# A change to a kernel

A Trainium2 kernel in Tile. Each change is traced through the code before it is run; then its result is given, and at the end why.

## The inputs

From the reference program:

~~~python
D_MODEL = 1024
BATCH = 1
SEQ = 256
DEPTH = 1
GRID_W = 64
CTX_LEN = 256
HEAD_DIM = 64
N_Q_HEADS = 8
N_KV_HEADS = 2
Q_GROUP = N_Q_HEADS // N_KV_HEADS
ATT_Q_W = N_Q_HEADS * HEAD_DIM
ATT_KV_W = N_KV_HEADS * HEAD_DIM
Q_BLOCK = 128
ROPE_THETA = 10000.0
ROPE_AXIS_DIM = HEAD_DIM // 2
HY_W = D_MODEL // 4
HY_ORDER = 2
HY_SHORT = 3
HY_BANDS = 16
HY_EMB = 2 * HY_BANDS + 1
HY_FFN = 64
HY_DECAY_TARGET = 1e-2
HY_DECAY_SHORT_PCT = 0.3
HY_DECAY_LONG_PCT = 1.5
FN_GROUPS = 4
FN_GROUP_W = D_MODEL // 16
FN_W = FN_GROUPS * FN_GROUP_W
MIX_W = ATT_Q_W + HY_W + FN_W
N_BRANCH = 3
OFF_Q = 0
OFF_K = OFF_Q + ATT_Q_W
OFF_V = OFF_K + ATT_KV_W
OFF_HY = OFF_V + ATT_KV_W
OFF_FN = OFF_HY + (HY_ORDER + 1) * HY_W
OFF_GATE = OFF_FN + FN_W
IN_W = OFF_GATE + N_BRANCH * D_MODEL
N_EXPERTS = 16
EXPERT_FF = 2 * D_MODEL
CAPACITY_FACTOR = 2
EPS = 1e-6
DEPTH_2 = 2
PLE_DIM = 256
D_MIX = D_MODEL
MLA_HEADS = 8
MLA_NOPE = 64
MLA_ROPE = 32
MLA_V = 64
Q_LORA = 256
KV_LORA = 128
def setup_inputs(seed=0):
    out = dict(first_inputs(seed))
    for name, value in second_inputs(seed + 1).items():
        if name != "x":
            out[name + "_2"] = value
    return out
def setup_inputs(seed=0):
    import zlib
    import numpy as np
    out = dict(_drawn_inputs(seed))
    spreads = {}
    factors = {'norm1_g': 5.089,
     'norm2_g': 5.782,
     'q_gain': 8.0,
     'k_gain': 8.0,
     'hy_short_b': 6.568,
     'hy_f_b1': 5.246,
     'hy_f_b2': 4.217,
     'hy_f_freq': 8.0,
     'q_norm_2': 7.341,
     'kv_norm_2': 3.752,
     'group_out_norm_2': 3.273}
    for name, (base, spread) in spreads.items():
        noise = np.random.default_rng([zlib.crc32(name.encode()), seed]).standard_normal(out[name].shape)
        drawn = base * np.exp(spread * noise) if base else spread * noise
        out[name] = jnp.asarray(drawn.astype(out[name].dtype))
    for name, factor in factors.items():
        out[name] = (out[name] * factor).astype(out[name].dtype)
    return out
~~~

## The kernel

This version passes the check below. Parts that the changes do not touch are left out, as marked.

~~~python
import math
from contextlib import ExitStack, nullcontext
import numpy as np
import concourse.bass as bass
import concourse.tile as tile
from concourse import mybir
from concourse._compat import with_exitstack
from concourse.masks import make_identity
F32 = mybir.dt.float32
F32R = mybir.dt.float32r
I32 = mybir.dt.int32
AF = mybir.ActivationFunctionType
OP = mybir.AluOpType
AX = mybir.AxisListType
PSUM = bass.MemoryType.PSUM
D = 1024
S = 256
KD = D // 128
EPS = 1e-6
NE = 16
# ... lines 21 to 28 left out
def _constants():
# ... lines 30 to 32 left out
    inv = 10000.0 ** (-np.arange(0, 32, 2, dtype=f64) / 32)
    ang = np.concatenate([(t // 64)[:, None] * inv, (t % 64)[:, None] * inv], axis=1)
# ... lines 35 to 52 left out
    fi[:, 0] = nyq
    frn = fr.copy()
    frn[:, 0] = nyq
    c["k_dft"] = np.concatenate([fr, fi, fi0[:, :128], frn[:, :128]], axis=1)
    gr, gi = 2.0 * fr.T / 512, 2.0 * fi0.T / 512
    gr[0] = 1.0 / 512
    gi[0] = nyq / 512
    c["k_idft"] = np.concatenate([gr, gi], axis=0)
    w = np.arange(64, dtype=f64)
    aw = 2.0 * math.pi * np.mod(np.outer(w, w), 64) / 64
    bd = np.zeros((128, 256))
    for g in range(2):
        bd[64 * g:64 * g + 64, 64 * g:64 * g + 64] = np.cos(aw)
        bd[64 * g:64 * g + 64, 128 + 64 * g:128 + 64 * g + 64] = np.sin(aw)
    c["k_bd"] = bd
    an = 2.0 * math.pi * np.mod(np.outer(t, t), 256) / 256
    c["k_cs"] = np.concatenate([np.cos(an) / 128, -np.sin(an) / 128], axis=1)
    d = t[:, None] - t[None, :]
    c["k_caus"] = np.where(d >= 0, 0.0, NEG)
    n = ((d >= 0) & (d <= 128)).astype(f64)
    n += (d >= 0) & (np.mod(d, 4) == 0) & (d <= 512)
    n += (d >= 0) & (np.mod(d, 16) == 0) & (d <= 2048)
    c["k_lnn"] = np.where(n > 0, 8.0 * np.log(np.maximum(n, 1.0)), NEG)
    inv_m = 10000.0 ** (-np.arange(0, 32, 2, dtype=f64) / 32)
    inv_d = 10000.0 ** (-np.arange(0, 64, 2, dtype=f64) / 64)
    c["k_inv"] = np.concatenate([inv_m, inv_d])[None, :]
    return {k: np.ascontiguousarray(v, dtype=np.float32) for k, v in c.items()}
def _split_2pi():
    rest, parts = 2.0 * math.pi, []
    for _ in range(3):
        e = math.floor(math.log2(rest))
        q = 2.0 ** (e - 10)
        p = math.floor(rest / q) * q
        parts.append(p)
        rest -= p
    parts.append(rest)
    return parts
class Builder:
    def __init__(self, ctx, tc, A, out, dbg=None, upto=99):
        self.ctx, self.tc, self.nc, self.A, self.out = ctx, tc, tc.nc, A, out
        self.dbg = dbg or (lambda *a: None)
        self.upto = upto
    def bcast_rows(self, ap_row, n):
        return bass.AP(tensor=ap_row.tensor, offset=ap_row.offset, ap=[[0, 128], [1, n]])
    def ring_tile(self):
        self.nload += 1
        n = self.nload % self.nring
        return self.ring[:, 2048 * n:2048 * n + 2048]
# ... lines 101 to 107 stand in the diff
                self.round = list(self.eslots)
            pool, tag, n, size = self.round.pop(0)
# ... lines 110 to 116 stand in the diff
            if opened:
                (src, key), i, opened = opened, 1, None
            else:
                opened = src, key = blocks.pop(0)
                i = 0
            self.nc.sync.dma_start(t[:, :2048], src[:, i])
            yield key, i, t[:, :2048]
    def shift(self, stack, n, side=None):
        kw = {"side": side} if side else {}
        stack.enter_context(self.tc.tile_pool(name="shift", bufs=1, **kw)).tile([128, n], F32, name="shift")
    def slot(self, i, nm, dt=F32):
        return self.M.tile([128, 2048], dt, name=nm, tag="x%d" % i)
    def mark(self, name):
        self.dbg("mark:" + name, None)
    def load(self, view, src):
        t = self.ring_tile()
        n = 1
        for x in view:
            n *= x
        v = t[:, :n]
        if len(view) == 2:
            v = v.rearrange("p (a b) -> p a b", a=view[0])
        self.nc.sync.dma_start(v, src)
        return v
    def load_cols(self, w, c0, n=256):
        return self.load([KD, n], w[:, c0:c0 + n].rearrange("(k p) n -> p k n", p=128))
    def load_rows(self, w, r0):
        return self.load([2, D], w[r0:r0 + 256, :].rearrange("(a p) n -> p a n", p=128))
    def mm3(self, out, lw, rw, start, stop, skip=False):
        mm = self.nc.tensor.matmul
        mm(out, lw[0], rw[0], start=start, stop=False, skip_group_check=skip)
        mm(out, lw[0], rw[1], start=False, stop=False, skip_group_check=skip)
        mm(out, lw[1], rw[0], start=False, stop=stop, skip_group_check=skip)
    def rstd(self, pool, ss, n, width, tag="rs"):
        nc = self.nc
        r = pool.tile([128, n], F32, name=tag, tag=tag)
        nc.scalar.activation(r, ss, AF.Sqrt, bias=self.eps, scale=1.0 / width)
        nc.vector.reciprocal(r, r)
        return r
    def sumsq(self, pool, junk, src, n_out=1, tag="ss"):
        nc = self.nc
        s = pool.tile([128, 1], F32, name=tag, tag=tag)
        nc.scalar.activation(junk, src, AF.Square, accum_out=s)
        return s
    def sin_reduced(self, pool, r, x, shape, tag):
        nc = self.nc
        k = pool.tile(shape, F32, name=tag, tag=tag)
        big = 1.5 * 2.0 ** 23
# ... lines 165 to 171 left out
    def run(self):
        nc, tc, ctx, A = self.nc, self.tc, self.ctx, self.A
        self.nload, self.nring = -1, RING_FIRST
        self.ring = ctx.enter_context(tc.tile_pool(name="ring", bufs=1)).tile([128, 2048 * RING], F32, name="wt")
        P = self.P = ctx.enter_context(tc.tile_pool(name="persist", bufs=1))
# ... lines 177 to 182 left out
        self.pw_dram = nc.dram_tensor("ple_scratch", (2, S, D), F32).ap()
        self.x1 = P.tile([128, 2, D], F32, name="x1")
        ab = self.ab = ExitStack()
        self.M = ctx.enter_context(tc.tile_pool(name="moe_in", bufs=1, side="right"))
        self.back = self.M.tile([128, 4, 256], F32, name="back")
        self.g2b = self.M.tile([128, D], F32, name="g2b")
        with ExitStack() as st:
            self.first_mixer(st)
        self.G = ctx.enter_context(tc.tile_pool(name="gains", bufs=1))
        self.pgu = ctx.enter_context(tc.tile_pool(name="c_gu", bufs=2, space=PSUM))
        self.pac = ctx.enter_context(tc.tile_pool(name="c_acc", bufs=2, space=PSUM))
        self.ptr = ctx.enter_context(tc.tile_pool(name="c_tr", bufs=2, space=PSUM))
        if self.upto >= 2:
            with ExitStack() as st:
                self.moe(st)
        ab.close()
        if self.upto < 3:
            return
        with ExitStack() as st:
            self.second(st)
    def first_mixer(self, st):
        nc, tc, A = self.nc, self.tc, self.A
        P, M, ident = self.P, self.M, self.ident
        L = st.enter_context(tc.tile_pool(name="a_long", bufs=1))
        WS = ExitStack()
        self.shift(WS, 56)
        self.ws = [(WS.enter_context(tc.tile_pool(name="a_ws", bufs=3)), 3)]
        self.nws = -1
        SX = ExitStack()
        LX = SX.enter_context(tc.tile_pool(name="a_tok", bufs=1, side="right"))
        S2 = ExitStack()
        L2 = S2.enter_context(tc.tile_pool(name="a_mid", bufs=1))
        pp = st.enter_context(tc.tile_pool(name="a_po", bufs=1, space=PSUM))
        pt = st.enter_context(tc.tile_pool(name="a_pt", bufs=2, space=PSUM))
        pm = st.enter_context(tc.tile_pool(name="a_ps", bufs=5, space=PSUM))
        T = nc.tensor.transpose
        mm = nc.tensor.matmul
        def mps(name="mm"):
            return pm.tile([128, 512], F32, name=name, tag="mm")
# ... lines 222 to 232 left out
        at = _ROWS[1]
        nc.sync.dma_start(rows[:_ROWS[0]], A["rows"])
        E = st.enter_context(ExitStack())
        E2 = E.enter_context(tc.tile_pool(name="a_ctx", bufs=1))
        EA = E.enter_context(ExitStack())
        E1 = EA.enter_context(tc.tile_pool(name="a_early", bufs=1))
# ... lines 239 to 260 left out
        g1b = self.back.rearrange("p a b -> p (a b)")
        g2b = self.g2b
        mod_ps = {}
        def mod_step(g, k):
            if k == 0:
                mod_ps[g] = mps("mod")
            ps = mod_ps[g]
            w = self.load([2048], A["w_mod"][0, k * 128:(k + 1) * 128, g * 2048:(g + 1) * 2048])
            for j in range(4):
                last = mm(ps[32 * j:32 * j + 32, :], cst[:, k].rearrange("p a b -> p (a b)"),
                          w[:, 512 * j:512 * j + 512], start=(k == 0), stop=(k == KD - 1), skip_group_check=True)
# ... lines 272 to 274 left out
        def mod_finish(g):
            ps = mod_ps[g]
            sb = L.tile([128, 512], F32, name="modsb", tag="modsb")
            nc.vector.tensor_copy(sb, ps)
# ... lines 279 to 286 left out
            if g > 0:
                j0, gb = (0, g1b) if g == 1 else (2, g2b)
                for c in range(2):
                    pb = mps()
                    mm(pb, ident[:, 32 * (j0 + c):32 * (j0 + c) + 1].to_broadcast([128, 128]), sb, start=True, stop=True)
                    nc.vector.tensor_tensor(gb[:, 512 * c:512 * c + 512], pb, gb[:, 512 * c:512 * c + 512], op=OP.add)
        def norm_T(src, dst, scaled):
            for h in range(2):
                xn = scaled(h)
                s = self.sumsq(L, xn, src[:, h])
                r = self.rstd(L, s, 1, D)
# ... lines 298 to 304 left out
        def affine(i, src, hi, lo):
            for k in range(KD):
                sc, sh = aff[:, k, i:i + 1], modc[:, k, i:i + 1]
                nc.scalar.activation(hi[:, k], src[:, k], AF.Identity, bias=sh, scale=sc)
                nc.vector.tensor_scalar(src[:, k], src[:, k], sc, sh, op0=OP.mult, op1=OP.add)
                if k % 2:
                    ks = slice(k - 1, k + 1)
# ... lines 312 to 314 left out
        norm_T(x, xT, lambda h: E1.tile([128, D], F32, name="xn", tag="xn"))
# ... lines 316 to 335 left out
        wq_raw = [self.load_cols(w_in, 256 * i) for i in range(2)]
# ... lines 337 to 343 left out
        cx = E2.tile([128, 2, D], F32, name="cx", tag="c0")
        for h in range(2):
            nc.sync.dma_start(cx[:, h], csrc[:, h])
        nc.sync.dma_start(g1b, self.bcast_rows(A["b_mod"][0, 2048:3072], D))
        nc.sync.dma_start(g2b, self.bcast_rows(A["b_mod"][0, 5120:6144], D))
# ... lines 349 to 351 left out
        for i in range(2):
            p = mps()
            mm(p[:64, :256], wl, rhs, start=True, stop=True)
# ... lines 355 to 362 left out
        for h in range(2):
            for d in range(2):
                p = mps()
                mm(p, hf[:, 1, 128 * h:128 * h + 128], w3[:, 512 * d:512 * d + 512], start=True, stop=True)
# ... lines 367 to 373 left out
        for i, (dst, tab, c0, pmi) in enumerate(((spA[:, 0], dft, 0, 0), (spA[:, 1], dft, 128, 0), (spB[:, 0], dftn, 0, 1),
                                                 (spB[:, 1], dft, 384, 1), (spD, dftn, 128, 0))):
            p = mps()
            with tc.issue_after(mod_last.ins) if i > 1 else nullcontext():
                for h in range(2):
                    mm(p, tab[:, h, c0:c0 + 128], fpm[:, h, pmi], start=(h == 0), stop=(h == 1))
# ... lines 380 to 385 left out
        for j in range(4):
            mm(p[:, j:j + 1], hsum[:, 128 * j:128 * j + 128], self.ones[:, :1], start=True, stop=True)
        hinv = L2.tile([128, 4], F32, name="hinv")
        nc.vector.reciprocal(hinv, p[:, :4])
# ... lines 390 to 401 left out
        EA.close()
        def by_k(w):
            return [self.wsplit(w[:, 4 * i:4 * i + 4], (4, 256), off=32) for i in range(2)]
        def tok_major(out, src, h, pieces):
            hs = slice(128 * h, 128 * h + 128)
            for k in range(KD):
                w2 = pieces[k // 4]
# ... lines 409 to 420 left out
        HN = st.enter_context(ExitStack())
        H1 = HN.enter_context(tc.tile_pool(name="a_heads", bufs=1))
# ... lines 423 to 453 left out
        for i in range(2):
            pieces = by_k(wq_raw[i])
            for j in range(2):
                for h in range(2):
                    hs = slice(128 * h, 128 * h + 128)
                    for k in range(4 * j, 4 * j + 4):
                        self.mm3(pq[h][:, 256 * i:256 * i + 256], (xh[:, k, hs], xl[:, k, hs]),
                                 (pieces[j][0][:, k % 4], pieces[j][1][:, k % 4]), k == 0, k == KD - 1, skip=True)
        for h in range(2):
            n = head_norm(pq[h].rearrange("p (g d) -> p g d", g=8), 8)
            o = rope(n, 8, h, 0)
            hs = slice(128 * h, 128 * h + 128)
# ... lines 466 to 475 left out
        cn = E2.tile([128, 2, D], F32, name="cn", tag="c1")
# ... lines 477 to 481 left out
        pieces = by_k(self.load_cols(w_in, 512))
        for src, isx in (((xh, xl), True), ((ch, cl), False)):
            for h in range(2):
                p = mps()
                tok_major(p[:, :256], src, h, pieces)
# ... lines 487 to 498 left out
                bs = slice(128 * b, 128 * b + 128)
# ... lines 500 to 502 left out
        HN.close()
        E.close()
        self.dbg("vv", vv)
        self.mark("hyc")
        LB = st.enter_context(ExitStack())
        B = LB.enter_context(tc.tile_pool(name="a_late", bufs=1))
        BX = SX.enter_context(tc.tile_pool(name="a_branch", bufs=1, side="right"))
# ... lines 510 to 513 left out
        for i in range(3):
            hyu = B.tile([128, 2, 258], F32, name="hyu", tag="hyu", bufs=1)
            nc.gpsimd.memset(hyu, 0.0)
            feat_major(self.load_cols(w_in, 768 + 256 * i),
# ... lines 518 to 525 left out
        feat_major(self.load_cols(w_in, 1536), lambda p: nc.scalar.activation(fu, p, AF.Copy))
        bh = BX.tile([128, KD, 256], F32R, name="bh")
        bl = BX.tile([128, KD, 256], F32R, name="bl")
        def split_to(k0, k1, src, cols_=slice(None)):
# ... lines 530 to 532 left out
        def gate(c, br):
            g_ = BX.tile([128, 2, 256], F32, name="gate", tag="gate", bufs=4)
            feat_major(self.load_cols(w_in, 1792 + 1024 * br + 256 * c),
# ... lines 536 to 539 left out
        def att_scores(n):
            h, i = divmod(n, 4)
            at_e[n] = []
            for g in range(2):
                p = mps()
                q = qs[:, 4 * g + i, 128 * h:128 * h + 128]
                mm(p, q, kh[:, g], start=True, stop=False)
                mm(p, q, kl[:, g], start=False, stop=True)
# ... lines 548 to 552 left out
                nc.scalar.activation(e, p, AF.Exp, bias=m, scale=0.125, accum_out=s)
                nc.vector.reciprocal(s, s)
                nc.vector.tensor_scalar(e, e, s, None, op0=OP.mult)
                at_e[n].append(e)
        def att_values(n):
# ... lines 558 to 567 left out
            for b in range(4):
                for g in range(2):
                    mm(po[64 * g:64 * g + 64, 128 * i:128 * i + 128], vv[:, b, g], PT[:, n % 2, b, g],
                       start=(b == 0), stop=(b == 3), skip_group_check=True)
            if i == 3:
                split_to(0, 4, po.rearrange("p (i n) -> p i n", i=4), slice(128 * h, 128 * h + 128))
        z = u[:, 0:2]
        hz = {}
        def hy_forward(o):
# ... lines 577 to 583 left out
            for f in range(2):
                p = mps()
                for ri in range(2):
                    for h in range(2):
                        c0 = 256 * ri + 128 * f
                        mm(p[:, 256 * ri:256 * ri + 256], dft[:, h, c0:c0 + 128], zt[:, h], start=(h == 0), stop=(h == 1))
# ... lines 590 to 598 left out
        def hy_inverse(o):
            zs = hz[o]
            p = mps()
            for c in range(2):
                for f in range(4):
                    mm(p[:, 256 * c:256 * c + 256], zs[:, f, 128 * c:128 * c + 128], idft[:, f], start=(f == 0), stop=(f == 3))
# ... lines 605 to 611 left out
        def fourier():
            fv = B.tile([128, 2, 2, 256], F32, name="fv", tag="t4k")
            for c in range(2):
                p = mps()
                for h in range(2):
                    mm(p[:, 256 * h:256 * h + 256], fu[:, c, 128 * h:128 * h + 128], bd, start=True, stop=True)
                nc.scalar.activation(fv[:, :, c], p.rearrange("p (h n) -> p h n", h=2), AF.Copy)
            p = mps()
            for c in range(2):
                for i in range(4):
                    h, ri = i // 2, i % 2
                    mm(p[:, 256 * c:256 * c + 256], fv[:, h, c, 128 * ri:128 * ri + 128], cs[:, h, ri], start=(i == 0), stop=(i == 3))
            split_to(6, 8, p.rearrange("p (c n) -> p c n", c=2))
        gates0 = []
        def fill_gate():
            gates0.append(gate(0, len(gates0)))
# ... lines 628 to 641 left out
        LB.close()
        S2.close()
        WS.close()
        B = st.enter_context(tc.tile_pool(name="a_router", bufs=1))
        RS = ExitStack()
        RT = RS.enter_context(tc.tile_pool(name="a_route", bufs=1))
        WS = ExitStack()
        self.ws = [(WS.enter_context(tc.tile_pool(name="a_ws2", bufs=3)), 3)]
        wb = A["w_branch"][0]
        mT = [self.slot(a, "mT%d" % a, F32R).rearrange("p (k n) -> p k n", k=KD) for a in range(2)]
        for c in range(4):
            self.mark("branch%d" % c)
            gts = gates0
            if c:
                gts = []
                for br in range(3):
                    gts.append(gate(c, br))
# ... lines 659 to 661 left out
            for g in range(2):
                src = bass.AP(tensor=wb.tensor, offset=wb.offset + g * 256 * D + 256 * c, ap=[[D, 64], [64 * D, 4], [1, 256]])
# ... lines 664 to 681 left out
        SX.close()
# ... lines 683 to 685 left out
        WX = ExitStack()
        self.ws.append((WX.enter_context(tc.tile_pool(name="a_ws3", bufs=3, side="right")), 3))
# ... lines 688 to 693 left out
        for k in range(KD):
            mm(p[:, :16], modc[:, 24 + k, 0:1].to_broadcast([128, 128]), wr[:, k], start=(k == 0), stop=(k == KD - 1))
        lgc = B.tile([128, 16], F32, name="lgc")
        nc.vector.tensor_copy(lgc, p[:, :16])
        both = B.tile([128, 2, 8], F32, name="both")
# ... lines 699 to 701 left out
        for i in range(2):
            for b in range(2):
                mm(p[64 * b:64 * b + 64, 8 * i:8 * i + 8], ident.rearrange("p (q i) -> p i q", i=2)[:, i], both[:, :, b::2],
                   start=True, stop=True, skip_group_check=True)
# ... lines 706 to 711 left out
        acc = [[mps("wo") for c in range(2)] for h in range(2)]
        def out_mms(k, h):
            hs = slice(128 * h, 128 * h + 128)
            for c in range(2):
                cs_ = slice(512 * c, 512 * c + 512)
                self.mm3(acc[h][c], (mT[0][:, k, hs], mT[1][:, k, hs]), (wo[k][0][:, cs_], wo[k][1][:, cs_]), k == 0, k == KD - 1)
        def router(h):
            hs = slice(128 * h, 128 * h + 128)
            xt = RT.tile([128, KD, 128], F32, name="xt", tag="xt", bufs=2)
            for c in range(2):
                sl = slice(512 * c, 512 * c + 512)
                t = RT.tile([128, 512], F32, name="yt", tag="yt", bufs=2)
                nc.vector.tensor_tensor(t, acc[h][c], g1b[:, sl], op=OP.mult)
# ... lines 725 to 731 left out
            junk = RT.tile([128, D], F32, name="sqj", tag="xt", bufs=2)
            nc.scalar.activation(junk, x[:, h], AF.Square, accum_out=s)
            r = rr[h] = B.tile([128, 1], F32, name="rr", tag="rr", bufs=2)
            nc.scalar.activation(r, s, AF.Sqrt, bias=self.eps, scale=1.0 / D)
            nc.vector.reciprocal(r, r)
            p = tps()
            for k in range(KD):
                mm(p[:16, :128], wra[:, k], xt[:, k], start=(k == 0), stop=(k == KD - 1))
# ... lines 740 to 748 left out
            nc.scalar.activation(affw[:, h], lg, AF.Exp, bias=m, scale=1.0, accum_out=s)
            nc.vector.reciprocal(s, s)
# ... lines 751 to 767 left out
        WX.close()
        WS.close()
        RS.close()
        first = list(self.eslots)
        self.open_wide("ring_last", WIDE_LAST, 2)
        self.ga = ExitStack()
        once = self.ga.enter_context(tc.tile_pool(name="ring_once", bufs=1, side="right"))
        self.round = first + [(once, "wp", 1, 2)] + self.eslots[len(first):]
        GA = self.ga.enter_context(tc.tile_pool(name="gather", bufs=1, side="right"))
# ... lines 777 to 805 left out
        for es in (slice(0, 4), slice(4, 16)):
# ... lines 807 to 815 left out
    def gather(self, e0, e1, ps):
        nc = self.nc
        mm = nc.tensor.matmul
        n = 32 * (e1 - e0)
        for k in range(KD):
            p = ps()[:, :n]
            a, i = divmod(k, 2)
            ks = slice(256 * a + i, 256 * a + 256, 2)
            for h in range(2):
                mm(p, self.x1[:, h, ks], self.ohr[:, h, e0:e1].rearrange("p e s -> p (e s)"), start=(h == 0), stop=(h == 1))
            dst, sc, sh = self.xg[k][:, 32 * e0:32 * e1], self.gaff[:, 0, k:k + 1], self.gaff[:, 1, k:k + 1]
            if k % 2:
                nc.scalar.activation(dst, p, AF.Identity, bias=sh, scale=sc)
            else:
                nc.vector.tensor_scalar(dst, p, sc, sh, op0=OP.mult, op1=OP.add)
    def moe(self, st):
        nc, tc, A = self.nc, self.tc, self.A
        P, M, ident = self.P, self.M, self.ident
        T = nc.tensor.transpose
        mm = nc.tensor.matmul
        xg, back = self.xg, self.back
        acc_ = [self.accps() for h in range(2)]
        acc = [[acc_[h][:, 512 * c:512 * c + 512] for c in range(2)] for h in range(2)]
        def gate_up(e):
            pga = self.gups()
            pup = self.gups()
            blocks = [(A[nm][0, e, 256 * a:256 * a + 256, :].rearrange("(p i) n -> p i n", i=2), (g, a))
                      for a in range(4) for g, nm in enumerate(("w_gate", "w_up"))]
            done = [0, 0]
            for (g, a), i, w in self.stream(blocks):
                done[g] += 1
                with self.tc.high_priority() if e == 0 and sum(done) <= 8 else nullcontext():
                    for j in range(4):
                        mm((pga, pup)[g][32 * j:32 * j + 32, :], xg[2 * a + i][:, 32 * e:32 * e + 32], w[:, 512 * j:512 * j + 512],
                           start=(done[g] == 1), stop=(done[g] == KD), skip_group_check=True)
            return pga, pup
        gu = gate_up(0)
        self.gather(4, NE, self.trps)
        W2 = ExitStack()
        ohw = W2.enter_context(tc.tile_pool(name="b_back", bufs=1)).tile([128, 2, 16, 32], F32, name="ohw")
        for h in range(2):
            nc.vector.tensor_tensor(ohw[:, h], self.oh[:, h], self.gw[:, h, :, None].to_broadcast([128, 16, 32]), op=OP.mult)
        for g in range(4):
            p = self.trps()
            for h in range(2):
                T(p[:, 128 * h:128 * h + 128], ohw[:, h, 4 * g:4 * g + 4].rearrange("p e s -> p (e s)"), ident)
            nc.scalar.activation(back[:, g], p[:, :256], AF.Copy)
        W2.close()
        self.ga.close()
        W = st.enter_context(tc.tile_pool(name="b_work", bufs=2))
        tables = self.second_tables(W)
        y4 = None
        for e in range(NE):
            g, r = divmod(e, 4)
            pga, pup = gu if e == 0 else gate_up(e)
            a = W.tile([128, 512], F32, name="a")
            silu = nc.scalar.activation(a, pga, AF.Silu)
            if e == NE - 1:
                warm = self.G.tile([128, 1], F32, name="warm")
                with tc.issue_after(silu.ins):
                    nc.scalar.activation(warm, self.eps, AF.Sqrt)
            mul = nc.vector.tensor_tensor(a, a, pup, op=OP.mult)
            if e == 2:
                with tc.issue_after(silu.ins), tc.issue_after(mul.ins):
                    tables()
            p = self.trps()
            av = a.rearrange("p (q b) -> p b q", b=4)
            for b in range(4):
                T(p[:, 128 * b:128 * b + 128], av[:, b], ident)
            aT = W.tile([128, 4, 128], F32, name="aT")
            nc.vector.tensor_copy(aT, p.rearrange("p (b n) -> p b n", b=4))
# ... lines 887 to 916 stand in the diff
                nc.vector.tensor_tensor(x2, x2, acc[h][c], op=OP.add)
                junk = W.tile([128, 512], F32, name="a")
                nc.scalar.activation(junk, x2, AF.Square, scale=D ** -0.5, accum_out=ms[:, 0, c:c + 1])
                nc.vector.tensor_tensor(hv[:, sl], x2, self.fg[:, sl], op=OP.mult)
                nc.scalar.activation(hv[:, sl], hv[:, sl], AF.Square, scale=D ** -0.5, accum_out=ms[:, 1, c:c + 1])
                nc.vector.tensor_tensor(xn[:, sl], x2, self.fgg[:, sl], op=OP.mult)
# ... lines 923 to 930 stand in the diff
            nc.vector.scalar_tensor_tensor(self.h[:, h], self.h[:, h], m[:, 3:4], self.fg, op0=OP.mult, op1=OP.mult)
        self.dbg("h0", self.h)
    def second_tables(self, W):
        nc, A, C = self.nc, self.A, self.G
        pi = W.tile([128, 2], I32, name="pi", bufs=1)
        nc.gpsimd.dma_start(pi, A["positions_2"][0].rearrange("(h p) -> p h", p=128))
        iv = W.tile([128, 48], F32, name="iv", bufs=1)
        nc.gpsimd.dma_start(iv, self.bcast_rows(A["k_inv"][0], 48))
        grow = W.tile([128, 128], F32, name="grow", bufs=1)
        nc.vector.memset(grow, 0.0)
        nc.gpsimd.dma_start(grow[:16], A["group_out_norm_2"].rearrange("l (r p) -> (l r) p", p=128))
        rows = W.tile([2, D], F32, name="grows", bufs=1)
        for i, row in enumerate((A["final_g"], A["norm_gains_2"][0, 0])):
            nc.gpsimd.dma_start(rows[i:i + 1], row.rearrange("(a n) -> a n", a=1))
        def rest():
            pf = W.tile([128, 2], F32, name="pf", bufs=1)
            nc.vector.tensor_copy(pf, pi)
            ang = W.tile([128, 2, 48], F32, name="ang", bufs=1)
            for h in range(2):
                nc.vector.tensor_scalar(ang[:, h], iv, pf[:, h:h + 1], None, op0=OP.mult)
            red = W.tile([128, 96], F32, name="cred", bufs=1)
            self.sin_reduced(W, red, ang.rearrange("p h n -> p (h n)"), [128, 96], "credk")
            hp = W.tile([128, 1], F32, name="hp", bufs=1)
            nc.vector.memset(hp, math.pi / 2)
            sn = W.tile([128, 2, 48], F32, name="sn", bufs=1)
            cn = W.tile([128, 2, 48], F32, name="cn", bufs=1)
            nc.scalar.activation(sn.rearrange("p h n -> p (h n)"), red, AF.Sin)
            nc.scalar.activation(red, red, AF.Abs)
            nc.scalar.activation(cn.rearrange("p h n -> p (h n)"), red, AF.Sin, bias=hp, scale=-1.0)
            self.rc, self.rs = {}, {}
            for nm, o, n in (("m", 0, 16), ("d", 16, 32)):
                tcs = C.tile([128, 2, 2, n], F32, name="rc" + nm)
                tsn = C.tile([128, 2, 2, n], F32, name="rs" + nm)
                for b in range(2):
                    nc.vector.tensor_copy(tcs[:, :, b], cn[:, :, o:o + n])
                    nc.vector.tensor_scalar(tsn[:, :, b], sn[:, :, o:o + n], -1.0 if b == 0 else 1.0, None, op0=OP.mult)
                self.rc[nm], self.rs[nm] = tcs, tsn
            p = self.trps()
            nc.tensor.transpose(p[:, :128], grow, self.ident)
            self.gcol = C.tile([128, 16], F32, name="gcol")
            nc.vector.tensor_copy(self.gcol, p[:, :16])
            self.eps2 = C.tile([128, 1], F32, name="eps2")
            nc.vector.memset(self.eps2, EPS * EPS)
            self.eps4 = C.tile([128, 1], F32, name="eps4")
            nc.vector.memset(self.eps4, 4.0 * EPS)
            self.fg, self.g0 = [C.tile([128, D], F32, name="gain", tag="gain", bufs=2) for _ in range(2)]
            for i, t in enumerate((self.fg, self.g0)):
# ... lines 978 to 981 left out
            self.fgg = W.tile([128, D], F32, name="fgg", bufs=1)
            nc.vector.tensor_tensor(self.fgg, self.fg, self.g0, op=OP.mult)
        return rest
    def gain(self, row):
        t = self.G.tile([128, D], F32, name="gain", tag="gain", bufs=2)
        self.nc.gpsimd.dma_start(t, self.bcast_rows(row, D))
        return t
    def second(self, st):
        nc, tc, A = self.nc, self.tc, self.A
        self.nload, self.nring = -1, RING
        C = self.C = st.enter_context(tc.tile_pool(name="c_long", bufs=1))
        self.shift(st, 16, "right")
        self.ws = [(st.enter_context(tc.tile_pool(name="c_ws", bufs=4, side="right")), 4)]
        self.nws = -1
        self.ws.append((st.enter_context(tc.tile_pool(name="c_ws2", bufs=2, side="right")), 2))
# ... lines 997 to 999 left out
        for nm, src in (("m", "k_caus"), ("d", "k_lnn")):
# ... lines 1001 to 1013 left out
    def open_ws(self):
        self.more_ws = ExitStack()
        self.ws.append((self.more_ws.enter_context(self.tc.tile_pool(name="c_ws3", bufs=2, side="right")), 2))
    def close_ws(self):
        self.ws.pop()
        self.more_ws.close()
    def trps(self):
        return self.ptr.tile([128, 512], F32, name="tr", tag="tr")
    def accps(self):
        return self.pac.tile([128, D], F32, name="acc", tag="acc")
    def gups(self):
        return self.pgu.tile([128, 512], F32, name="gu", tag="gu")
    def wide(self):
        self.nwide += 1
        pool, tag = self.wides[self.nwide % len(self.wides)]
        return pool.tile([128, D], F32, name="nt", tag=tag, bufs=3 if tag == "nt" else 1)
    def wsplit(self, src, shape, n=D, off=0):
# ... lines 1031 to 1033 left out
        for pool, c in self.ws:
            if i < c:
                break
            i -= c
        hi = pool.tile([128, D + 64], F32R, name="wh", tag="wh")[:, off:off + n]
        lo = pool.tile([128, D + 64], F32R, name="wl", tag="wl")[:, off:off + n]
# ... lines 1040 to 1043 left out
        nc.vector.tensor_tensor(lo, src, hi.bitcast(F32), op=OP.subtract)
        return hi, lo
    def by_k(self, w):
        return [self.wsplit(w[:, 4 * i:4 * i + 4], (4, 256)) for i in range(2)]
    def tok_major(self, out, h, pieces):
        hs = slice(128 * h, 128 * h + 128)
        for k in range(KD):
            w2 = pieces[k // 4]
            self.mm3(out, (self.hh[:, k, hs], self.hl[:, k, hs]), (w2[0][:, k % 4], w2[1][:, k % 4]), k == 0, k == KD - 1, skip=True)
    def norm_rstd(self, src, junk, width, half=False):
        nc = self.nc
        s = self.G.tile([128, 1], F32, name="ns", tag="ns", bufs=4)
        nc.scalar.activation(junk, src, AF.Square, accum_out=s)
        r = self.G.tile([128, 1], F32, name="nr", tag="nr", bufs=4)
        if half:
            nc.scalar.activation(r, s, AF.Sqrt, bias=self.eps4, scale=4.0 / width)
        else:
            nc.scalar.activation(r, s, AF.Sqrt, bias=self.eps, scale=1.0 / width)
        nc.vector.reciprocal(r, r)
        return r
    def pre_norm_half(self, h, g):
        nc = self.nc
        r = self.norm_rstd(self.h[:, h], self.wide(), D)
# ... lines 1067 to 1069 left out
    def to_operand(self, h, xn, r):
        nc = self.nc
        for q in range(2):
            sl = slice(512 * q, 512 * q + 512)
# ... lines 1074 to 1078 left out
            dst = (slice(None), slice(4 * q, 4 * q + 4), slice(128 * h, 128 * h + 128))
            nc.scalar.activation(self.hh[dst], pv, AF.Copy)
            nc.vector.tensor_tensor(self.hl[dst], pv, self.hh[dst].bitcast(F32), op=OP.subtract)
    def between(self, l, n, half, nxt, gate=None, g=None):
# ... lines 1083 to 1085 left out
        def step(h, src):
# ... lines 1087 to 1090 left out
            r = self.norm_rstd(src, self.wide() if junk is None else junk, D, half)
# ... lines 1092 to 1099 left out
    def rows_linear(self, w, nk, lhs, step, tail=None):
        acc, ws = {}, {}
        def tile_k(k):
            if k % 2 == 0:
                ws["raw"] = self.load_rows(w, 128 * k)
            ws[k] = self.wsplit(ws["raw"][:, k % 2], None, off=32)
        def mms(k, h, cols=(0, 1)):
            if h not in acc:
                acc[h] = [self.gups(), self.gups()] if h and tail else self.accps()
            hs = slice(128 * h, 128 * h + 128)
            for c in cols:
                cs = slice(512 * c, 512 * c + 512)
                self.mm3(acc[h][c] if h and tail else acc[h][:, cs], (lhs[0][:, k, hs], lhs[1][:, k, hs]), (ws[k][0][:, cs], ws[k][1][:, cs]),
                         k == 0, k == nk - 1)
        self.nws = 7 - (nk - 8) % 8
        for k in range(nk):
            tile_k(k)
            mms(k, 0)
            if k < nk - 8:
                mms(k, 1)
        step(0, acc[0])
        self.mark("rows1")
        for cols in ((0,), (1,)) if tail else ((0, 1),):
            for k in range(nk - 8, nk):
                mms(k, 1, cols)
        if tail:
            tail(0, acc[1][0])
            tail(1, acc[1][1])
        else:
            step(1, acc[1])
    def ffn(self, l, i):
        nc, A = self.nc, self.A
        hh, hl = self.hh, self.hl
        self.mark("ffn")
        wgt, wup = A["ffn_gate_2"][l, i], A["ffn_up_2"][l, i]
        with ExitStack() as FS:
            self.shift(FS, 48)
            F = FS.enter_context(self.tc.tile_pool(name="c_act", bufs=1))
            NF = DFF // 128
            ah = F.tile([128, NF, 256], F32R, name="ah")
            al = F.tile([128, NF, 256], F32R, name="al")
            def act(p):
                self.nfs += 1
                s = self.M.tile([128, 256], F32, name="fs", tag=("back", "g2b")[self.nfs % 2])
                nc.scalar.activation(s, p[:, 0:256], AF.Silu)
                nc.vector.tensor_tensor(s, s, p[:, 256:512], op=OP.mult)
                return s
            def put(dst, src):
                nc.scalar.activation(ah[dst], src, AF.Copy)
                nc.vector.tensor_tensor(al[dst], src, ah[dst].bitcast(F32), op=OP.subtract)
            self.nws = -1
            pieces = []
# ... lines 1152 to 1158 stand in the diff
                    s = act(p)
                    p2 = self.trps()
                    for b in range(2):
# ... lines 1162 to 1167 stand in the diff
                wu = self.load_cols(wup, 256 * c)
                for b in range(2):
                    p = self.gups()
                    for gi, w in ((0, wg), (1, wu)):
                        w2 = self.wsplit(w[:, :, 128 * b:128 * b + 128], (KD, 128), off=32)
                        for k in range(KD):
                            self.mm3(p[:, 256 * gi:256 * gi + 256], (w2[0][:, k], w2[1][:, k]), (hh[:, k], hl[:, k]),
                                     k == 0, k == KD - 1, skip=True)
                    put((slice(None), 2 * c + b), act(p))
            self.mark("down")
            step = self.between(l, 4 * i + 1, True, (l, 2) if i == 0 else (l, 6))
            self.rows_linear(A["ffn_down_2"][l, i], NF, (ah, al), step)
    def embed(self, l, Q):
        nc, A = self.nc, self.A
        pp = Q.tile([128, 2, 256], F32, name="pp")
        nc.gpsimd.dma_start(pp, A["p_2"][l, 0].rearrange("(h p) d -> p h d", p=128))
        w = self.load_rows(A["w_ple_2"][l], 0)
        pT = Q.tile([128, 2, 2, 128], F32, name="pT")
        p = self.trps()
        for h in range(2):
            for k in range(2):
                nc.tensor.transpose(p[:, 256 * h + 128 * k:256 * h + 128 * k + 128], pp[:, h, 128 * k:128 * k + 128], self.ident)
        nc.scalar.activation(pT.rearrange("p h k n -> p (h k n)"), p, AF.Copy)
        t = {}
        def product(h, c):
            if c == 0:
                t[h] = self.wide()
            p = self.gups()
            for k in range(2):
                nc.tensor.matmul(p, pT[:, h, k], w[:, k, 512 * c:512 * c + 512], start=(k == 0), stop=(k == 1))
            nc.scalar.activation(t[h][:, 512 * c:512 * c + 512], p, AF.Copy)
            if c == 1:
                nc.gpsimd.dma_start(self.pw_dram[l, 128 * h:128 * h + 128, :], t[h])
        return [lambda h=h, c=c: product(h, c) for h in range(2) for c in range(2)]
    def ple(self, l):
        nc, A = self.nc, self.A
        self.mark("ple")
        def gate(h, f):
            t, pw = self.wide(), self.wide()
            nc.gpsimd.dma_start(pw, self.pw_dram[l, 128 * h:128 * h + 128, :])
            nc.scalar.activation(t, f, AF.Sigmoid)
            nc.vector.tensor_tensor(t, t, pw, op=OP.mult)
            return t, pw
        if l == 0:
            step, tail = self.between(l, 7, False, (1, 0), gate), None
        else:
            g = self.gain(A["norm_gains_2"][l, 7])
            step, tail = self.between(l, 7, False, None, gate, g), self.last_half(l, g)
        self.rows_linear(A["w_ple_gate_2"][l], KD, (self.hh, self.hl), step, tail)
    def last_half(self, l, g):
# ... lines 1218 to 1221 left out
        def tail(c, acc):
            cs = slice(512 * c, 512 * c + 512)
            sig = nc.scalar.activation(t[:, cs], acc, AF.Sigmoid)
# ... lines 1225 to 1229 left out
            with self.tc.issue_after(sig.ins):
                nc.scalar.activation(s[:, 2:3], self.eps, AF.Sqrt)
            nc.vector.tensor_tensor_reduce(fg[:, cs], t[:, cs], t[:, cs], 1.0, 0.0, OP.mult, OP.add, s[:, 1:2])
            nc.vector.tensor_tensor(s[:, 0:1], s[:, 0:1], s[:, 1:2], op=OP.add)
            nc.scalar.activation(s[:, 3:4], s[:, 0:1], AF.Sqrt, bias=self.eps, scale=1.0 / D)
            nc.vector.tensor_tensor(t[:, cs], t[:, cs], g[:, cs], op=OP.mult)
            nc.vector.reciprocal(s[:, 3:4], s[:, 3:4])
            for c in range(2):
                cs = slice(512 * c, 512 * c + 512)
# ... lines 1239 to 1253 left out
    def mixer(self, l):
        nc, A, C, ident = self.nc, self.A, self.C, self.ident
        T, mm = nc.tensor.transpose, nc.tensor.matmul
        hh, hl = self.hh, self.hl
        with ExitStack() as XS:
            self.shift(XS, 16)
            X = XS.enter_context(self.tc.tile_pool(name="c_mix", bufs=1))
# ... lines 1261 to 1264 left out
            vd = self.M.tile([128, 2, 512], F32, name="vd", tag="g2b")
            parts = [(0, 416, lambda h, a, b: z[:, h, a:b]),
# ... lines 1267 to 1269 left out
            def col_load(c, p):
                col_w[c] = self.by_k(self.load_cols(w_in, min(256 * c, NIN - 256)))
                col_p[c] = p
            def col_half(c, h):
# ... lines 1274 to 1277 left out
                for a, b, dst in parts:
# ... lines 1279 to 1301 left out
            for h in range(2):
                ss = X.tile([128, 2], F32, name="lss", tag="lss", bufs=2)
                junk = self.wide()
                for i, (a, b) in enumerate(((0, 256), (256, 384))):
                    nc.scalar.activation(junk[:, a:b], z[:, h, a:b], AF.Square, scale=(b - a) ** -0.5, accum_out=ss[:, i:i + 1])
                nc.scalar.activation(ss, ss, AF.Sqrt, bias=self.eps, scale=1.0)
                nc.vector.reciprocal(ss, ss)
# ... lines 1309 to 1314 left out
                dst = (slice(None), slice(0, 3), slice(128 * h, 128 * h + 128))
# ... lines 1316 to 1320 left out
            YS = ExitStack()
            Y = YS.enter_context(self.tc.tile_pool(name="c_mla", bufs=1, side="right"))
            qm = Y.tile([128, 8, 96], F32, name="qm")
            km = Y.tile([128, 8, 96], F32, name="km")
            vm = self.M.tile([128, 2, 8, 64], F32, name="vm", tag="back")
# ... lines 1326 to 1333 left out
            for h in range(2):
                hs = slice(128 * h, 128 * h + 128)
# ... lines 1336 to 1343 left out
                for c in range(2):
                    p = self.gups()
                    cs = slice(512 * c, 512 * c + 512)
# ... lines 1347 to 1381 left out
            def dil_heads(h):
                hs = slice(128 * h, 128 * h + 128)
# ... lines 1384 to 1398 left out
            def group_norm(h):
                hs = slice(128 * h, 128 * h + 128)
                sq = self.wide().rearrange("p (k n) -> p k n", k=8)
                p = self.trps()
                for gi in range(2):
                    ks = slice(4 * gi, 4 * gi + 4)
                    nc.scalar.activation(sq[:, ks], oT[:, ks, hs], AF.Square)
                    for t in range(4):
                        mm(p[:, 128 * gi:128 * gi + 128], self.ones, sq[:, 4 * gi + t], start=(t == 0), stop=(t == 3), skip_group_check=True)
                r = X.tile([128, 512], F32, name="or", tag="au", bufs=3)[:, :256]
                nc.scalar.activation(r, p[:, :256], AF.Sqrt, bias=self.eps, scale=1.0 / 512)
                nc.vector.reciprocal(r, r)
                for gi in range(2):
# ... lines 1412 to 1414 left out
                    dst = (slice(None), slice(4 * gi, 4 * gi + 4), hs)
# ... lines 1416 to 1428 left out
            YS.close()
            self.open_ws()
            self.mark("dil1")
            with self.tc.tile_pool(name="c_embed", bufs=1, side="right") as Q:
# ... lines 1433 to 1440 left out
    def attend(self, X, PTs, h, po, q, k, v, mask, scale, oT):
        nc, ident = self.nc, self.ident
        T, mm = nc.tensor.transpose, nc.tensor.matmul
        e = 128 * (h + 1)
        per = 512 // e
        nb = h + 1
        def group(n0):
# ... lines 1448 to 1450 left out
            for i in range(per):
                mm(p[:, e * i:e * i + e], q(n0 + i, h), k(n0 + i, e), start=True, stop=True, skip_group_check=True)
            for i in range(per):
                nc.vector.tensor_tensor_reduce(u[:, i], p[:, e * i:e * i + e], mask[:, h, :e], -scale, 3e38, OP.add, OP.min,
                                               st[:, 0, i:i + 1])
            for i in range(per):
                nc.scalar.activation(u[:, i], u[:, i], AF.Exp, bias=st[:, 0, i:i + 1], scale=-1.0, accum_out=st[:, 1, i:i + 1])
            nc.vector.reciprocal(st[:, 2, :per], st[:, 1, :per])
# ... lines 1459 to 1467 left out
            for i in range(per):
                n = n0 + i
                for b in range(nb):
                    mm(po[64 * (n % 2):64 * (n % 2) + 64, 128 * (n // 2):128 * (n // 2) + 128], v(n, b),
                       PT[:, 128 * (nb * i + b):128 * (nb * i + b) + 128], start=(b == 0), stop=(b == nb - 1), skip_group_check=True)
# ... lines 1473 to 1481 left out
    at, r0 = {}, 0
    for nm, n in (("c", 8), ("cctx", 8), ("bmod", 48), ("n1", 8), ("n2", 8), ("sw", 18), ("sb", 6), ("hb", 4)):
        at[nm] = r0
# ... lines 1485 to 1496 left out
def kernel(**inputs):
# ... lines 1498 to 1504 left out
    for name, a in given.items():
        arrays[f"in_{name}_dram"] = a
        A[name] = nc.dram_tensor(f"in_{name}_dram", a.shape, mybir.dt.from_np(a.dtype), kind="ExternalInput").ap()
    out = nc.dram_tensor("out_0_dram", (1, S, D), F32, kind="ExternalOutput").ap()
# ... lines 1509 to 1512 left out
~~~

## The check

Each version is built for the chip and then run in the instruction-level simulator with its race detector on. The run must end, and the outputs must be finite and agree with the reference within bounds. A version can fail by a data race, a semaphore race, a deadlock, NaN or inf, wrong values, a read of memory that it has not written, or a refusal by the build. The simulator fills memory that was never written with NaN and refuses most reads of bytes that still belong to an earlier tile. Tile gives a tile its slot at its first write; tiles of one tag take their slots in the order in which the code first writes them, while other ready work may be reordered; a deadlock over slots is found when the kernel is built. The race detector takes semaphore waits and drains, with what follows from them, as order. Queue order serves between TensorE's matmuls and transposes, except in the row-tile case below; on another engine it does not order a compute instruction's write after an earlier compute instruction's read, whatever the distance. It also counts as data races, when nothing orders them, two engines on one PSUM bank and 32-partition quadrant, reads included; two matmuls from different row tiles of one tiling mode into one bank and quadrant; and two Pool instructions in which different Q7 cores both read or both write the same 16 partitions, the cores being counted from each operand's start partition. A wait on an engine's compute instruction covers its earlier compute instructions. Most reads of SBUF or PSUM bytes last written under another tensor's name are refused, padding included.

## Change 1, to the kernel above

~~~diff
--- before.py
+++ after.py
@@ -101,7 +101,7 @@
     def open_wide(self, name, wide, narrow):
         pool = self.ab.enter_context(self.tc.tile_pool(name=name, bufs=1, side="right"))
         self.eslots += [(pool, "wp", wide, 2)] * wide + [(pool, "wt", narrow, 1)] * narrow
-    def stream(self, blocks):
+    def stream(self, blocks, parts=None):
         blocks, opened = list(blocks), None
         while blocks or opened:
             if not self.round:
@@ -110,7 +110,11 @@
             t = pool.tile([128, 2048 * size], F32, name=tag, tag=tag, bufs=n) if pool else self.ring[:, tag:tag + 2048 * size]
             if size == 2 and blocks:
                 src, key = blocks.pop(0)
-                self.nc.sync.dma_start(t, src.rearrange("p i n -> p (i n)"))
+                if parts and key in parts:
+                    for q in range(4):
+                        self.nc.sync.dma_start(t[:, 1024 * q:1024 * q + 1024], src[:, q // 2, 1024 * (q % 2):1024 * (q % 2) + 1024])
+                else:
+                    self.nc.sync.dma_start(t, src.rearrange("p i n -> p (i n)"))
                 for i in range(2):
                     yield key, i, t[:, 2048 * i:2048 * i + 2048]
                 continue
@@ -887,30 +891,50 @@
             pd = self.trps()
             blocks = [(A["w_down"][0, e, 512 * j:512 * j + 512, :].rearrange("(p i b) n -> p i (b n)", i=2, b=2), j) for j in range(4)]
             t = 0
-            for j, i, w in self.stream(blocks):
+            for j, i, w in self.stream(blocks, (3,) if e == NE - 1 else None):
                 for b in range(2):
                     for c in range(4):
                         mm(pd[32 * c:32 * c + 32, :256], aT[:, 2 * i + b, 32 * j:32 * j + 32],
                            w[:, 1024 * b + 256 * c:1024 * b + 256 * c + 256], start=(t == 0), stop=(t == 15), skip_group_check=True)
                     t += 1
+            if e == NE - 1:
+                break
             if r == 0:
                 y4 = W.tile([128, D], F32, name="y4", tag="y4%d" % (g % 2), bufs=1)
             for c in range(4):
                 nc.vector.tensor_tensor(y4[32 * r:32 * r + 32, 256 * c:256 * c + 256], pd[32 * c:32 * c + 32, :256],
                                         self.g2b[32 * c:32 * c + 32, 256 * c:256 * c + 256], op=OP.mult)
-            if r == 3:
+            if r == (3 if g < 3 else 2):
+                n = 32 * (r + 1)
                 for h in range(2):
                     for c in range(2):
-                        mm(acc[h][c], back[:, g, 128 * h:128 * h + 128], y4[:, 512 * c:512 * c + 512],
-                           start=(g == 0), stop=(g == 3), skip_group_check=True)
+                        mm(acc[h][c], back[:n, g, 128 * h:128 * h + 128], y4[:n, 512 * c:512 * c + 512],
+                           start=(g == 0), stop=False, skip_group_check=True)
+            if e == NE - 4:
+                late = W.tile([128, D], F32, name="y4", tag="y40", bufs=1)
+                backc, g2c, yc = [late[:, 256 * i:256 * i + 256] for i in range(3)]
+                for c in range(4):
+                    ps = slice(32 * c, 32 * c + 32)
+                    nc.vector.tensor_copy(backc[ps], back[96:128, 3])
+                    nc.vector.tensor_copy(g2c[ps], self.g2b[ps, 256 * c:256 * c + 256])
+        nc.vector.tensor_tensor(yc, pd[:, :256], g2c, op=OP.mult)
+        for h in range(2):
+            for c in range(4):
+                ps = slice(32 * c, 32 * c + 32)
+                mm(acc[h][c // 2][:, 256 * (c % 2):256 * (c % 2) + 256], backc[ps, 128 * h:128 * h + 128], yc[ps],
+                   start=False, stop=True, skip_group_check=True)
         self.hh = self.slot(0, "hh", F32R).rearrange("p (k n) -> p k n", k=KD)
         self.hl = self.slot(1, "hl", F32R).rearrange("p (k n) -> p k n", k=KD)
         self.h = self.x1
         self.wides = [(W, "y40"), (self.M, "g2b")]
         self.nwide = -1
+        self.first = None
         for h in range(2):
             hv, xn = self.wide(), self.wide()
             ms = W.tile([128, 2, 2], F32, name="ms", bufs=2)
+            order = ExitStack()
+            if self.first:
+                order.enter_context(tc.issue_after(self.first[0].ins))
             for c in range(2):
                 sl = slice(512 * c, 512 * c + 512)
                 x2 = self.x1[:, h, sl]
@@ -923,8 +947,10 @@
             m = W.tile([128, 4], F32, name="mm", bufs=2)
             nc.vector.tensor_tensor(m[:, 0:2], ms[:, :, 0], ms[:, :, 1], op=OP.add)
             nc.vector.scalar_tensor_tensor(m[:, 2:3], m[:, 0:1], EPS, m[:, 1:2], op0=OP.mult, op1=OP.add)
-            nc.scalar.activation(m[:, 2:3], m[:, 2:3], AF.Sqrt, bias=self.eps2, scale=1.0)
-            nc.vector.reciprocal(m[:, 2:3], m[:, 2:3])
+            root = nc.scalar.activation(m[:, 2:3], m[:, 2:3], AF.Sqrt, bias=self.eps2, scale=1.0)
+            inv = nc.vector.reciprocal(m[:, 2:3], m[:, 2:3])
+            order.close()
+            self.first = self.first or (root, inv)
             self.to_operand(h, xn, m[:, 2:3])
             nc.scalar.activation(m[:, 3:4], m[:, 0:1], AF.Sqrt, bias=self.eps, scale=1.0)
             nc.vector.reciprocal(m[:, 3:4], m[:, 3:4])
@@ -1152,7 +1178,10 @@
             for h in range(2):
                 for c in range(2):
                     if h == 0:
-                        pieces.append([self.by_k(self.load_cols(w, 256 * c)) for w in (wgt, wup)])
+                        with ExitStack() as order:
+                            for i_ in self.first or ():
+                                order.enter_context(self.tc.issue_after(i_.ins))
+                            pieces.append([self.by_k(self.load_cols(w, 256 * c)) for w in (wgt, wup)])
                     p = self.gups()
                     for gi in range(2):
                         self.tok_major(p[:, 256 * gi:256 * gi + 256], h, pieces[c][gi])
@@ -1162,6 +1191,7 @@
                         nc.tensor.transpose(p2[:, 128 * b:128 * b + 128], s[:, 128 * b:128 * b + 128], self.ident)
                     put((slice(None), slice(2 * c, 2 * c + 2), slice(128 * h, 128 * h + 128)),
                         p2[:, :256].rearrange("p (b n) -> p b n", b=2))
+            self.first = None
             self.mark("ffnm")
             for c in range(2, NF // 2):
                 wg = self.load_cols(wgt, 256 * c)
~~~

### Trace

1. The diff, hunk by hunk.
- `stream` gains `parts`. A listed key is loaded by four DMAs of 1024 columns into the same `wp` tile.
- `moe`, expert 15: block `j = 3` is passed as `parts`, and the loop breaks before the `y4` writes.
- `moe`, scatter: group 3 fires at `r == 2` on `back[:96]`, `y4[:96]`, always with `stop=False`.
- `moe`, `e == 12`: new tile `late` (tag `y40`, bufs=1), views `backc`, `g2c`, `yc`, eight VectorE copies.
- After the loop: one `yc` product from `pd`, then eight K=32 matmuls into `acc`.
- Norm loop: `self.first`, with `issue_after` around `h = 1`.
- `ffn`: `issue_after` around the first weight loads, then `self.first = None`.

2. The split load. `t` is [128, 4096] and `src` is `p i (b n)`, shape [128, 2, 2048]. q=0 takes `src[:, 0, 0:1024]` into `t[:, 0:1024]`. q=1 takes `src[:, 0, 1024:2048]` into 1024:2048. q=2 takes `src[:, 1, 0:1024]` into 2048:3072, and q=3 takes `src[:, 1, 1024:2048]` into 3072:4096. This is the layout of `"p i n -> p (i n)"`, with each column named once. If key 3 meets a narrow slot, the unchanged branch runs. The four destinations are disjoint and cover the tile.

3. The `break` at e=15. It comes after the `stream` loop, so all 16 values of `t` are issued and `pd` is complete. The removed work is four VectorE reads of `pd` and the four full matmuls of group 3. Does `pd` stay alive until the `yc` product? No `trps()` call stands between the break and `tensor_tensor(yc, pd[:, :256], g2c)`. The next `tr` tile comes later, in `to_operand`.

4. The shortened scatter. g=0,1,2 fire at e=3,7,11 with n=128. g=3 fires at e=14 with n=96. `y4` for g=3 has tag `y41`, and its rows 0:32, 32:64 and 64:96 are written at e=12, 13, 14. The read `y4[:96]` touches written rows only. `back[:96, 3]` comes from `activation(back[:, g], p[:, :256], AF.Copy)`. `start=(g == 0)` still opens each bank once: `acc_[h]` is [128, 1024] fp32, two 2 KiB banks, and `acc[h][c]` is one whole bank.

5. Slot order of tag `y40`. Its tiles are `y4` of g=0, `y4` of g=2, `late`, then `hv` for h=0 and `hv` for h=1 (`wides[0]`, at nwide 0 and 2). Can `late` wait on a reader that waits on it? `y4` of g=2 is last read at e=11, before the first write of `late` at e=12. `late` is last read by the eight final matmuls. `hv` for h=0 is first written after `tensor_tensor(x2, x2, acc[h][c], op=OP.add)`, which follows those matmuls anyway. No cycle forms, and no space is added.

6. Contents of `late`. `backc` is columns 0:256, `g2c` 256:512, `yc` 512:768. Columns 768:1024 are never read. The copies fill `backc[ps]` from `back[96:128, 3]` (expert 15's rows) and `g2c[ps]` from `g2b[ps, 256c:256c+256]` for ps = 0:32 up to 96:128, so all 128 partitions are written. Each copy has one SBUF input and works on 32 partitions starting at a quadrant boundary. The `yc` product has one PSUM input and one SBUF input, both from partition 0. Row block c of `pd` holds output columns 256c:256c+256, matching `g2c`. `g2b` is read here before `xn` takes its tag.

7. The eight final matmuls, run by hand for h=0.
- c=0: `backc[0:32, 0:128]` and `yc[0:32]` into `acc[0][0][:, 0:256]`, first bank.
- c=1: `backc[32:64]` and `yc[32:64]` into `acc[0][0][:, 256:512]`, first bank.
- c=2: partitions 64:96 into `acc[0][1][:, 0:256]`, second bank.
- c=3: partitions 96:128 into `acc[0][1][:, 256:512]`, second bank.
- h=1 repeats this on the two banks of `acc_[1]`.

The arithmetic holds. `start=False` lands on columns whose written-bits g=0 set, so each product adds. Each output spans 128 partitions (M=128), so all four quadrants of its bank.

8. Do c=0 and c=1 write one bank from different row tiles? The Trainium skill, "TensorE: Matmul & The Clock Gate", states that the row position of a matmul follows the start partition of `lhsT` and `rhs`, and that K=32 matmuls in distinct row groups run concurrently. c=0 starts at partition 0 and c=1 at 32. Both have K=32 and M=128, so they share a tiling mode and differ in row tile. The Trainium skill, "PSUM — Partial Sum Buffer", states that different row tiles cannot access one bank at the same time, that software must synchronise them, and that disjoint columns of a bank and quadrant do not avoid a collision. The disjoint halves 0:256 and 256:512 therefore give no protection.

9. Does anything order the pair? The two matmuls are neighbours on the TensorE queue. Both wait on the same VectorE write of `yc`, which releases them together. Neither reads what the other writes, and both outputs are views of one tile, `acc_[0]`. Tile gives two TensorE instructions queue order only, and the check excludes queue order across row tiles. No wait or drain stands between them in the printed lines. The `issue_after` blocks start later and add only issue-order edges. The same unordered pair occurs for c=2,3 and twice more for h=1: four pairs in all, on every schedule.

10. Is the K=96 matmul at e=14 also in conflict with the K=32 ones? They share banks, but K=96 starts at row 0 and spans three 32-row strips, a different tiling from K=32. Also, e=15's transposes wait on VectorE work, with the `pd` matmuls in between. This is not a further finding.

11. The ordering edges in the norm loop. For h=1, ScalarE instructions in the block queue behind h=0's `root`. That `root` depends on h=0 data only, so the edge points forward in code order. `xn` for h=1 waits for the `g2b` slot, which h=0's `to_operand` frees. Those readers depend on nothing from h=1. No cycle.

12. The ordering edges in `ffn`. `wsplit` instructions queue behind `root` and `inv` of h=0, both traced earlier. `self.first` is set in `moe` before any `ffn` call, and `or ()` covers later calls, so the name always exists. `root` and `inv` do not need `ws` slots, so no slot cycle arises.

13. Weighing. Steps 2 to 6, 11 and 12 close: no unwritten read, no slot cycle, no new space, legal operands. Steps 7 to 9 leave one fault that does not depend on timing: `acc[h][c // 2]` sends row tiles 0 and 32 into one bank and row tiles 64 and 96 into another, on all quadrants, with only queue order between them. The simulated sums would be right, so the race detector decides. The forecast is a data race in PSUM, first met at the c=1 matmul of h=0 after the expert loop.

Verdict before the run: it fails with a data race (chance of passing: 7 in 100).

### Result

The version failed with a data race.

~~~text
PsumBankConflict: PSUM bank conflict (core 0): PE WRITE(acc_3073) and the earlier PE WRITE(acc_3073) both use PSUM bank 2, partitions 0-31, and nothing orders them: the earlier instruction is PE instruction #3873 and engine PE is only synchronized with PE instructions through #3872. PSUM collision: two Tensor Engine matmuls from different row tiles (stationary operands at SBUF partitions 0 and 32, tiling mode 32x128) write the same PSUM bank quadrant (partitions 0-127 and 0-127) without ordering. The PE array runs different row tiles of one tiling mode concurrently; on trn2 this is NRT error 1004 (PSUM_COLLISION) at 4 or more fp32 columns per matmul and silently wrong sums at 1-2 columns.
Prior Instruction I-5916 :  PE Matmult wait:S[DVE_49]>=536 out=[dt.float32@acc_3073_set:[[1024, 128], [1, 256]]] in=[dt.float32@y4_5398_set+512:[[1024, 32], [1, 256]], dt.float32@y4_5398_set:[[1024, 32], [1, 128]]] start_tensor_calc=False stop_tensor_calc=True tile_size=(32, 128) tile_position=(0, 0) 
Current Instruction I-5917 :  PE Matmult out=[dt.float32@acc_3073_set+256:[[1024, 128], [1, 256]]] in=[dt.float32@y4_5398_set+33280:[[1024, 32], [1, 256]], dt.float32@y4_5398_set+32768:[[1024, 32], [1, 128]]] start_tensor_calc=False stop_tensor_calc=True tile_size=(32, 128) tile_position=(32, 0) 
~~~

## Trying a fix

Steps 7 to 9 found this: I-5916 and I-5917 are the c=0 and c=1 matmuls of h=0, positions (0, 0) and (32, 0), tile size (32, 128), both in bank 2 of acc_3073. All eight matmuls need one common row tile.

~~~diff
--- before.py
+++ after.py
@@ -899,4 +899,9 @@
                     t += 1
             if e == NE - 1:
+                gy = W.tile([128, 512], F32, name="a")
+                g2c, yc = gy[:, :256], gy[:, 256:]
+                for c in range(4):
+                    ps = slice(32 * c, 32 * c + 32)
+                    nc.vector.tensor_copy(g2c[ps], self.g2b[ps, 256 * c:256 * c + 256])
                 break
             if r == 0:
@@ -913,14 +918,12 @@
             if e == NE - 4:
                 late = W.tile([128, D], F32, name="y4", tag="y40", bufs=1)
-                backc, g2c, yc = [late[:, 256 * i:256 * i + 256] for i in range(3)]
+                nc.vector.memset(late, 0.0)
                 for c in range(4):
                     ps = slice(32 * c, 32 * c + 32)
-                    nc.vector.tensor_copy(backc[ps], back[96:128, 3])
-                    nc.vector.tensor_copy(g2c[ps], self.g2b[ps, 256 * c:256 * c + 256])
+                    nc.vector.tensor_copy(late[ps, 256 * c:256 * c + 256], back[96:128, 3])
         nc.vector.tensor_tensor(yc, pd[:, :256], g2c, op=OP.mult)
         for h in range(2):
             for c in range(4):
-                ps = slice(32 * c, 32 * c + 32)
-                mm(acc[h][c // 2][:, 256 * (c % 2):256 * (c % 2) + 256], backc[ps, 128 * h:128 * h + 128], yc[ps],
+                mm(acc[h][c // 2][:, 256 * (c % 2):256 * (c % 2) + 256], late[:, 256 * c + 128 * h:256 * c + 128 * h + 128], yc,
                    start=False, stop=True, skip_group_check=True)
         self.hh = self.slot(0, "hh", F32R).rearrange("p (k n) -> p k n", k=KD)
~~~

Each matmul now has K=128 from partition 0, so queue order serves. The zeroed rows of late leave only row block c of yc in each product. The four masks fill the 1024 columns of y40; g2c and yc take an existing slot of tag a, free once expert 14's tile has been read. No space is added and no slot cycle is seen. The remaining risk is a fault in the norm or ffn ordering that the first one hid. Chance of passing: 86 in 100.

The patched version passed the check.

The run confirms that the race is gone and that the masked sums agree with the reference; the patched version was not run on a chip. It cures the fault and gives up the four concurrent K=32 row tiles and the early `g2c` copies. "All eight matmuls need one common row tile" is too strong: one row tile per bank, or a wait, would also serve. The load split and the `issue_after` hunks were not tested alone.

## Why change 1 failed

Different row tiles of one tiling mode run concurrently and must not write one bank and quadrant without synchronisation: the message and the Trainium skill, "PSUM — Partial Sum Buffer", both give this rule. Before the change, the scatter used all 128 rows of `back[:, g, ...]`, a single row tile, so queue order sufficed. A chip would be harmed: both sources give error 1004 from 4 fp32 columns per matmul, and these write 256 (not run on a chip).

The trace in hindsight. Step 8 found the cause and step 9 showed the pair unordered; the message names exactly that pair.

Step 9 has one false statement: "Both wait on the same VectorE write of `yc`". The wait on `DVE_49` stands on I-5916 alone; I-5917 has none. The finding is unaffected.

Step 2 rests partly on the left-out `eslots` setup, step 12 on left-out `wsplit` lines. Step 10 closed on differing tilings; the message does not name those pairs, and it shows PE synchronized through #3872, which covers the earlier K=96 matmuls into `acc`. The patched version keeps the lines of steps 2, 4, 11 and 12, the `break` of step 3 and the order of the `y40` tiles in step 5, which settles them for the simulator. It changes the contents of `late` that step 6 traced. "The simulated sums would be right" in step 13 was not run.

To carry over. When a matmul is split into K=32 or K=64 pieces whose operands start at different partitions, list the PSUM bank and quadrants each piece writes. Two matmuls from different row tiles of one tiling mode must not write one bank and quadrant without a wait or a drain that orders them, even on disjoint columns.
